# A change to a kernel

A Trainium2 kernel in raw Bass. Each change is traced through the code before it is run; then its result is given, and at the end why.

## The inputs

From the reference program:

~~~python
D_MODEL = 4096
BATCH = 1
SEQ = 256
DEPTH = 1
CHUNK = 64
WINDOW = 128
WIN_CHUNKS = WINDOW // CHUNK
ATTN_HEAD_DIM = 128
ATTN_Q_HEADS = D_MODEL // 256
ATTN_KV_HEADS = ATTN_Q_HEADS // 4
ATTN_WIDTH = ATTN_Q_HEADS * ATTN_HEAD_DIM
KV_WIDTH = ATTN_KV_HEADS * ATTN_HEAD_DIM
HGRN_HEADS = D_MODEL // 256
HGRN_EXPAND = 128
HGRN_HEAD_V = 128
HGRN_WIDTH = HGRN_HEADS * HGRN_EXPAND
HGRN_V_WIDTH = HGRN_HEADS * HGRN_HEAD_V
SPLITS = (ATTN_WIDTH, KV_WIDTH, KV_WIDTH, ATTN_WIDTH,
          HGRN_WIDTH, HGRN_WIDTH, HGRN_V_WIDTH, HGRN_V_WIDTH,
          D_MODEL, D_MODEL)
N_IN = int(sum(SPLITS))
SPLIT_POINTS = tuple(int(p) for p in np.cumsum(SPLITS)[:-1])
EPS = 1e-6
kernel_name = "hybrid_swa_sink_hgrn2_gated_merge"
_drawn_inputs = setup_inputs
def setup_inputs(seed: int = 0) -> dict:
    key = jax.random.key(seed)
    ks = jax.random.split(key, 10)
    f32 = jnp.float32
    x = jax.random.normal(ks[0], (BATCH, SEQ, D_MODEL), f32)
    norm_gain = 1.0 + 0.02 * jax.random.normal(ks[1], (DEPTH, D_MODEL), f32)
    w_in = jax.random.normal(ks[2], (DEPTH, D_MODEL, N_IN), f32) * D_MODEL ** -0.5
    attn_sinks = 0.5 * jax.random.normal(ks[3], (DEPTH, ATTN_Q_HEADS), f32)
    lb_logits = jax.random.normal(ks[4], (DEPTH + 1, HGRN_WIDTH), f32)
    hgrn_norm_gain = 1.0 + 0.02 * jax.random.normal(ks[5], (DEPTH, HGRN_V_WIDTH), f32)
    w_up_attn = jax.random.normal(ks[6], (DEPTH, ATTN_WIDTH, D_MODEL), f32) * ATTN_WIDTH ** -0.5
    w_up_hgrn = jax.random.normal(ks[7], (DEPTH, HGRN_V_WIDTH, D_MODEL), f32) * HGRN_V_WIDTH ** -0.5
    w_out = jax.random.normal(ks[8], (DEPTH, D_MODEL, D_MODEL), f32) * D_MODEL ** -0.5
    final_norm_gain = 1.0 + 0.02 * jax.random.normal(ks[9], (D_MODEL,), f32)
    return {"x": x, "norm_gain": norm_gain, "w_in": w_in, "attn_sinks": attn_sinks,
            "lb_logits": lb_logits, "hgrn_norm_gain": hgrn_norm_gain,
            "w_up_attn": w_up_attn, "w_up_hgrn": w_up_hgrn, "w_out": w_out,
            "final_norm_gain": final_norm_gain}
def setup_inputs(seed=0):
    import zlib
    import numpy as np
    out = dict(_drawn_inputs(seed))
    spreads = {}
    factors = {'norm_gain': 5.871, 'attn_sinks': 8.0, 'hgrn_norm_gain': 8.0, 'final_norm_gain': 2.81}
    for name, (base, spread) in spreads.items():
        noise = np.random.default_rng([zlib.crc32(name.encode()), seed]).standard_normal(out[name].shape)
        drawn = base * np.exp(spread * noise) if base else spread * noise
        out[name] = __import__('jax').numpy.asarray(drawn.astype(out[name].dtype))
    for name, factor in factors.items():
        out[name] = (out[name] * factor).astype(out[name].dtype)
    return out
~~~

## The kernel

This version passes the check below. Parts that the changes do not touch are left out, as marked.

~~~python
from contextlib import ExitStack
import concourse.bass as bass
from concourse import mybir
P = 128
F32 = mybir.dt.float32
F32R = mybir.dt.float32r
U32 = mybir.dt.uint32
ALU = mybir.AluOpType
ACT = mybir.ActivationFunctionType
AX = mybir.AxisListType
AX_X = AX.X
SEQ = 256
# ... lines 13 to 18 left out
GH = 4
# ... lines 20 to 22 left out
BLK = GH * HD
WID = HEADS * HD
UT = WID // P
NB = D // BLK
# ... lines 27 to 32 left out
C_GB = C_GA + D
HALVES = [P // 2 >> i for i in range(7)]
NL = len(HALVES)
INNER = range(1, NL - 1)
L_G = len(INNER)
L_END = L_G + 1
L_X = L_END + 1
SEEN = P + CHUNK
BACK_AT = [P // 2 // m - 1 for m in HALVES]
BACK = list(range(31, -1, -1))
T_LEV = 0
T_DIAG = T_LEV + NL * P // 2
T_AM = T_DIAG + P
T_SCAN = T_AM + P + SEEN
T_ID = T_SCAN + SEQ
T_MEAN = T_ID + P
T_BACK = T_MEAN
T_ALL = T_MEAN + P
X_CUTS = [0, 512, 1536, 2560, D]
SQ = 512
SQ_N = D // SQ
SQ_AT = [4 + 3 * i for i in range(SQ_N)]
FINAL = [0, BLK] + [D - BLK - i * 2 * BLK for i in (2, 1, 0)] + [D]
BY_DVE, BY_ACT = [0, 2, 4], [1, 3]
RING = 4
KEPT = 4
SPLIT = KT - RING - KEPT
WARM = 10
WARM_NEXT = 6
N_HG = GROUPS * 4 * KT
N_KV = N_HG + 2 * KT
N_AT = N_KV + GROUPS * 2 * KT
N_UP = N_AT + 2 * KT
N_UB = N_UP + NB * UT
N_OUT = N_UB + NB * UT
QUADS = 6
SPAN = 5
LEAD = 2
PAIR = [LEAD + SPAN * p + 3 for p in range(QUADS)]
UNITS = LEAD + QUADS * 7
BLOCKS = NB - 1
RAWS = 6
# ... lines 75 to 81 stand in the diff
    return b * UNITS + (k if k < LEAD else LEAD + 7 * ((k - LEAD) // SPAN) + (k - LEAD) % SPAN)
def quad_unit(b, p, i):
    return b * UNITS + LEAD + 7 * p + i
def is_pair(k):
    return k >= LEAD and (k - LEAD) % SPAN >= 3
def spent(b, k):
    if not is_pair(k):
        return plain_unit(b, k) + 1
    p, second = (k - LEAD) // SPAN, (k - LEAD) % SPAN == 4
    return quad_unit(b, p, S_HI if second else S_B11) + 1
LEVEL_ARGS = [22, 23, 24, 25, 26]
SUB = 32
SUBS = P // SUB
HG_TURN = {20: [0], 29: [1], 30: [2, 3], 0: [4], 8: [5, 6, 7], 9: [8, 9, 10], 10: [11, 12, 13], 11: [14, 15]}
B_TURN = {29: [0], 30: [1, 2], 31: [3], 0: [4], 8: [5, 6, 7], 9: [8, 9, 10], 10: [11, 12, 13], 11: [14, 15]}
B_HI_AT = [14, 15, 16, 17]
B_LO_AT = [28, 29, 30, 31]
FIRST_TURN = {17: [0, 1], **{k: [k - 16] for k in range(18, KT)}}
QA_FIRST = {14: [0], 16: [1], 18: [2, 3], 20: [4, 5], 21: [6, 7], 22: [8, 9], 23: [10, 11], 24: [12, 13], 25: [14, 15]}
QA_AT = {10: [0, 1], 11: [2, 3], 12: [4, 5], 14: [6, 7], 15: [8], 16: [9, 10], 17: [11], 19: [12, 13], 20: [14, 15]}
P_AT = {5: [0, 1, 2], 6: [3, 4, 5], 7: [6, 7, 8], 8: [9, 10, 11], 9: [12, 13, 14, 15]}
Y_FROM = 4
MIX_X = {6: 0, 8: 1, 10: 2, 12: 3}
MIX_SUM = {14: 0, 38: 1, 40: 2, 42: 3}
MIX_HI = {44: 0, 45: 1, 46: 2, 47: 3}
MIX_LO = {50: 0, 52: 1, 54: 2, 56: 3}
I_BACK = {14: [0], 16: [1], 20: [2], 31: [3]}
HG_STAGE = 12
HG_COPY = 16
MASK_AT = {13: [0, 1, 2, 3], 17: [4, 5, 6, 7]}
Y_AT = [0, 2] + [GH * (j - 1) for j in range(2, NB)]
def count(base, per=0, it=0):
    def c(k=0, unit=1):
        if isinstance(it, int):
            return (base + per * it + k) // unit
        assert per % unit == 0
        return it * (per // unit) + (base + k) // unit
    return c
def build(nc, x, norm_gain, w_in, attn_sinks, lb_logits, hgrn_norm_gain, w_up_attn, w_up_hgrn,
          w_out, final_norm_gain, tables, out):
    ctx = ExitStack()
    with ctx:
# ... lines 124 to 150 left out
        def at(base, name, shape, dt=F32):
            n = 4
            for s in shape[1:]:
                n *= s
            return nc.alloc_sbuf_tensor_at(name, shape, dt, offset=base), base + n
        a_hi, b1 = at(region_base, "a_hi", [P, UT, SEQ], F32R)
        a_lo, b2 = at(b1, "a_lo", [P, UT, SEQ], F32R)
        b_hi, b3 = at(b2, "b_hi", [P, UT, SEQ], F32R)
        b_lo, _ = at(b3, "b_lo", [P, UT, SEQ], F32R)
        decay, q = at(region_base, "decay", [P, L_X + 1, SEQ])
        at_m, q = at(q, "at_m", [P, TT, P])
        fg, q = at(q, "fg", [P, SEQ])
        kf, q = at(q, "kf", [P, SEQ])
        gl, _ = at(q, "gl", [P, SEQ])
        near, q = at(q, "near", [P, SEQ])
        own_hi, q = at(q, "own_hi", [P, SEQ], F32R)
        own_lo, q = at(q, "own_lo", [P, SEQ], F32R)
        ones, q = at(q, "ones", [P, P], F32R)
        qd, q = at(q, "qd", [P, len(INNER), SEQ // 2])
        cross, q = at(q, "cross", [P, P])
        osq, q = at(q, "osq", [P, TT, P])
        msq, q = at(q, "msq", [P, 8])
        rs, q = at(q, "rs", [P, 8])
        bb, q = at(q, "bb", [P, TT, BLK])
        turn_h, q = at(q, "turn_h", [P, TT, BLK])
        land_h, q = at(q, "land_h", [P, GH, SEQ])
        assert q <= b2
        x_in, q = at(region_base, "x_in", [P, TT, D])
        vrow, q = at(q, "vrow", [80, P])
        lbw, q = at(q, "lbw", [P, 80])
        xr, q = at(region_base, "xr", [P, TT, D])
        fgain, q = at(q, "fgain", [P, D])
        sq_o, q = at(q, "sq_o", [P, BLK])
        raw_g, _ = at(raw_base, "raw_g", [P, RAWS, 2, BLK])
        lo_g, _ = at(raw_base, "lo_g", [P, RAWS, 2, BLK], F32R)
        mixes = []
        q = region_base
        for name in ("sum_e", "dif_f"):
            m_hi, q = at(q, name + "_hi", [P, QUADS, P], F32R)
            m_lo, q = at(q, name + "_lo", [P, QUADS, P], F32R)
            mixes.append((m_hi, m_lo))
        (e_hi, e_lo), (f_hi, f_lo) = mixes
        g_hi, q2 = at(kv_base, "dif_g_hi", [P, QUADS, P], F32R)
        g_lo, _ = at(q2, "dif_g_lo", [P, QUADS, P], F32R)
# ... lines 195 to 202 stand in the diff
        hx2, q = at(q, "hx2", [P, 2, BLK], F32R)
        assert q <= proj_base
        hx3, _ = at(tab_base, "hx3", [P, 2, BLK], F32R)
        proj, _ = at(proj_base, "proj", [P, NB, GH * SEQ])
        kept_hi, q = at(proj_base, "kept_hi", [P, KEPT, BLK], F32R)
        kept_lo, q = at(q, "kept_lo", [P, KEPT, BLK], F32R)
        sq_x, q = at(proj_base, "sq_x", [P, SQ])
        sq_v, q = at(q, "sq_v", [P, SQ])
        warm, q = at(q, "warm", [P, P])
        q = proj_base + 4 * 4 * GH * SEQ
        s_sb, q = at(q, "s_sb", [P, P + SEQ])
        p_t, q = at(q, "p_t", [P, 3, P])
        qw, q = at(q, "qw", [P, SEQ])
        aa, q = at(q, "aa", [P, TT, HD])
        mx, q = at(q, "mx", [P, 8])
        negm, q = at(q, "negm", [P, 8])
        rowsum, q = at(q, "rowsum", [P, 8])
        esink, q = at(q, "esink", [P, 8])
        den, q = at(q, "den", [P, 8])
        rden, q = at(q, "rden", [P, 8])
        turn_a, q = at(q, "turn_a", [P, TT, BLK])
        assert q <= proj_base + 4 * NB * GH * SEQ
        sig_b = k_att[:, :, :].rearrange("p h t -> p (h t)").rearrange("p (t n) -> p t n", t=TT)
        y_row = v_att
        his = [w_hi[:, 0:2, :], w_hi[:, 2:4, :], hx2[:, :, :], hx3[:, :, :]]
        acc = ctx.enter_context(nc.psum_tensor("acc", [P, 2, 2 * BLK], F32))
        lev = ctx.enter_context(nc.psum_tensor("lev", [P, 2 * 512], F32))
        mis = ctx.enter_context(nc.psum_tensor("mis", [P, 512], F32))
        outp = ctx.enter_context(nc.psum_tensor("outp", [P, 512], F32))
        c11, c21, c12, c22 = lev[:, 0:BLK], lev[:, BLK:2 * BLK], mis[:, :], outp[:, :]
        b_p1, b_q6, b_p5, b_p7 = acc[:, 0, 0:BLK], acc[:, 0, BLK:2 * BLK], acc[:, 1, 0:BLK], acc[:, 1, BLK:2 * BLK]
        w_landed = [sem(f"w_landed{i}") for i in range(RING)]
        hi_ready = sem("hi_ready")
        lo_ready = sem("lo_ready")
        pe_done = sem("pe_done")
        tile0_done = sem("tile0_done")
        ident_in, tab_in, vec_in, sink_in = sem("ident_in"), sem("tab_in"), sem("vec_in"), sem("sink_in")
        x_landed = [sem(f"x_landed{i}") for i in range(len(X_CUTS) - 1)]
        eps_set, warm_set = sem("eps_set"), sem("warm_set")
        xsq, xsq_v = sem("xsq"), sem("xsq_v")
        xs_sum, xs_root, xs_rs = sem("xs_sum"), sem("xs_root"), sem("xs_rs")
        x_tr, h_hi_done, h_lo_done = sem("x_tr"), sem("h_hi_done"), sem("h_lo_done")
# ... lines 245 to 265 left out
        g_landed = [sem(f"g_landed{i}") for i in range(RAWS)]
        g_hi_ready, g_lo_ready, unit_done = sem("g_hi_ready"), sem("g_lo_ready"), sem("unit_done")
        t_summed, mix_x_done, mix_summed, mix_hi_done, mix_lo_done = sem("t_summed"), sem("mix_x_done"), sem("mix_summed"), sem("mix_hi_done"), sem("mix_lo_done")
        c_copied, p1_copied, drained, gate_done = sem("c_copied"), sem("p1_copied"), sem("drained"), sem("gate_done")
# ... lines 270 to 292 left out
        def own_table(t, i):
# ... lines 294 to 297 left out
            return blocks.unsqueeze(2).broadcast_to([P, P // 2 // m, m])
# ... lines 299 to 326 left out
        def _(sp):
# ... lines 328 to 374 left out
            def wait_spent(q):
                b, k = q // KT, q % KT
                sp.wait_ge(unit_done, spent(b, k))
                if is_pair(k):
                    sp.wait_ge(t_summed, 4 * (b * QUADS + (k - LEAD) // SPAN + 1))
            gates = w_in_r[:, :, C_GA:C_GA + 2 * D].rearrange("p c (two n) -> p c two n", two=2)
            for j in range(1, NB):
                for k in range(KT):
                    q = (j - 1) * KT + k
                    r = q % RAWS
                    if q >= RAWS:
                        wait_spent(q - RAWS)
                    elif q < RING:
# ... lines 388 to 390 left out
                    sp.dma_start(raw_g[:, r, :, :], gates[:, k, :, j * BLK:(j + 1) * BLK]).then_inc(g_landed[r], 16)
            fgain_rows = final_norm_gain.rearrange("(a d) -> a d", a=1).broadcast_to([P, D])
# ... lines 393 to 396 left out
            for r in range(RING):
                to = (r + SHIFT) % RING
                wait_spent(max(q for q in range(BLOCKS * KT) if q % RAWS == to))
# ... lines 400 to 422 left out
        def _(pe):
# ... lines 424 to 490 left out
            def keep_warm(times):
                for _ in range(times):
# ... lines 493 to 510 left out
            def hgrn_group(n, g, hd, prev_slot, side):
                before = [(i_copied, g), (silu_done, g), (staged, g * 2 + 1), (staged, g * 2 + 2)]
                for b in range(4):
                    free = before[b] if side or b >= 2 else None
                    for k in range(KT):
# ... lines 516 to 521 left out
                        elif b == 0 and k % 2 == 0 and k // 2 + 2 < KT // 2:
# ... lines 523 to 572 left out
            def plain(b, k):
                u, r = plain_unit(b, k), (b * KT + k) % RAWS
# ... lines 575 to 579 left out
                for o, half, tok, _ in meet:
# ... lines 581 to 586 left out
            def products(u, meet, start, stop):
                pe.wait_ge(g_hi_ready, u + 1)
                for o, (l_hi, l_lo), half, _, fresh in meet:
# ... lines 590 to 595 left out
            def quad(b, p):
                k = PAIR[p]
                r1, r2 = (b * KT + k) % RAWS, (b * KT + k + 1) % RAWS
# ... lines 599 to 602 left out
                if p == 0 and b:
                    pe.wait_ge(drained, DRAINS * b)
# ... lines 605 to 610 left out
                products(quad_unit(b, p, S_B11), [(b_p1, a11, 0, lo_g[:, r1, 0, :], True)], start, stop)
                products(quad_unit(b, p, S_T41), [(c21, a22, 0, tlo[:, T4, :], False), (b_p5, d, 1, tlo[:, T1, :], True)], start, stop)
                products(quad_unit(b, p, S_T23), [(b_q6, e, 0, tlo[:, T2, :], True), (b_p7, f, 1, tlo[:, T3, :], True)], start, stop)
# ... lines 614 to 626 left out
            project(count(N_OUT), [(c_copied, 4 * BLOCKS), (drained, DRAINS * BLOCKS)], True)
# ... lines 628 to 654 left out
        def _(act):
            def round_step(n, k, fresh=False, shift=0):
# ... lines 657 to 660 left out
                nc.scalar.activation(w_hi[:, k % RING, :], raw[:, (k // 2 + shift) % RING, k % 2, :], ACT.Copy).then_inc(hi_ready, 1)
            def round_last(n, k):
# ... lines 663 to 666 left out
                elif k >= SPLIT + KEPT:
                    act.wait_ge(pe_done, n(k - RING - KEPT + 1))
                to = kept_hi[:, k - SPLIT, :] if SPLIT <= k < SPLIT + KEPT else w_hi[:, k % RING, :]
                nc.scalar.activation(to, raw[:, (k // 2 + SHIFT) % RING, k % 2, :], ACT.Copy).then_inc(hi_ready, 1)
# ... lines 671 to 677 left out
            def hgrn_epilogue(b, par, n_end, slot, g, first=False):
                if b == 2:
                    act.wait_ge(pe_done, n_end)
                    act.wait_ge(q_turned, g + 1)
                    for t, to in enumerate((rows(slot + 2)[:, 0, :], turn_h[:, 1, :])):
                        m = nc.scalar.activation(to, acc[:, par, t * BLK:(t + 1) * BLK], ACT.Copy, scale=small[:, 8 + t:9 + t])
                    m.then_inc(i_copied, 1)
                elif b == 3:
                    act.wait_ge(pe_done, n_end)
                    scaled(rows(slot + 3), par, ACT.Silu).then_inc(silu_done, 1)
                elif b == 0:
# ... lines 689 to 694 left out
            def hgrn_copy(b, g, slot):
                act.wait_ge(f_turned if b == 0 else q_turned, g + 1)
                nc.scalar.activation(flat(slot + b), land_h[:, :, :].rearrange("p h t -> p (h t)"), ACT.Copy
# ... lines 698 to 706 left out
            def hgrn_side(k, hd, groups, slot, b, last=False):
                if k == 2:
                    act.wait_ge(own_mul, hd(1))
                    nc.scalar.activation(own_hi[:, :], gl[:, :], ACT.Copy).then_inc(own_hi_done, 1)
                if k == 13:
                    act.wait_ge(cross_done, hd(1))
                    nc.scalar.activation(cross[:, :], outp[:, SEQ:SEQ + P], ACT.Copy).then_inc(cross_copied, 1)
# ... lines 714 to 721 left out
                if k == 31 and last:
                    act.wait_ge(bb_tr, b + 1)
                    nc.scalar.activation(b_hi[:, bass.ds(hd(0), 1), :].rearrange("p one t -> p (one t)"), mis[:, 0:SEQ], ACT.Copy,
                                         scale=vec[:, bass.ds(hd(64), 1)]).then_inc(b_hi_done, 1)
            def b_rounded(k, hd):
                if k in B_HI_AT:
                    u = B_HI_AT.index(k)
                    nc.scalar.activation(b_hi[:, bass.ds(hd(u), 1), :].rearrange("p one t -> p (one t)"), land_h[:, u, :], ACT.Copy,
                                         scale=vec[:, bass.ds(hd(u + 64), 1)]).then_inc(b_hi_done, 1)
            def attn_side(k, hd):
# ... lines 732 to 738 left out
                if k == 15:
                    act.wait_ge(aa_tr, hd(1))
                    nc.scalar.activation(a_hi[:, bass.ds(hd(0), 1), :].rearrange("p one t -> p (one t)"), lev[:, 512:512 + SEQ], ACT.Copy
                                         ).then_inc(a_hi_done, 1)
            def attn_load(k, g, qslot, b):
                if k == 12:
                    nc.scalar.activation(qw[:, :], heads(qslot)[:, b, :], ACT.Copy, scale=SCALE).then_inc(qw_done, 1)
# ... lines 746 to 756 left out
            def input_pair(p):
                act.wait_ge(x_tr, p + 1)
                for i in range(2):
                    kt = 2 * p + i
                    m = nc.scalar.activation(h_hi[:, kt, :], spots[p % 4][:, i * SEQ:(i + 1) * SEQ], ACT.Copy, scale=vec[:, kt:kt + 1])
# ... lines 762 to 765 left out
            def hgrn_group(n, hd, g, slot, prev_slot, side, prior=None, first=False):
                for b in range(4):
                    for k in range(KT):
# ... lines 769 to 771 left out
                        if first and b == 0:
# ... lines 773 to 776 left out
                            if k == KT - 4:
                                act.dma_start(sink[:, :], attn_sinks.broadcast_to([P, HEADS])).then_inc(sink_in, 16)
# ... lines 779 to 809 left out
            for b in range(4):
                for k in range(KT):
# ... lines 812 to 816 left out
                    if k == HG_STAGE:
                        if b == 0:
                            hgrn_epilogue(3, 1, n(0), last_set, GROUPS)
                        elif b == 1:
                            act.wait_ge(i_turned, GROUPS)
                            stage(turn_h, 0, n(KT), ACT.Copy)
                        elif b == 2:
                            act.wait_ge(pe_done, n(2 * KT))
                            scaled(v_att, 1, ACT.Copy).then_inc(v_copied, 1)
                        elif b == 3:
                            act.wait_ge(k_turned, 1)
                            stage(turn_h, 0, n(3 * KT), ACT.Copy)
# ... lines 829 to 833 left out
                    elif k >= 16:
                        attn_load(k % 16, 0, 0, 0)
            with hinted(act, GROUPS) as g:
                n = count(N_KV, 2 * KT, g)
                hd = count(-GH, GH, g)
                for b in range(2):
                    for k in range(KT):
# ... lines 841 to 847 left out
                        if k == 7 and b == 1:
                            stage(turn_a, 0, n(KT), ACT.Copy)
                        if k == 25 and b == 1:
                            act.wait_ge(qa_turned, g)
                            nc.scalar.activation(flat((g % 2) * 2), flat(NB - 1), ACT.Copy).then_inc(qa_ready, 1)
# ... lines 853 to 872 left out
            def mix_round(v):
                if v in MIX_HI:
# ... lines 875 to 879 left out
                    nc.scalar.activation(to, mix_x[:, i, :, :], ACT.Copy).then_inc(mix_hi_done, 1)
            def ups(n, v):
                for k in range(UT):
# ... lines 883 to 886 left out
                    if k == 3 and 2 <= v <= NB:
                        act.wait_ge(pe_done, n(0))
                        nc.scalar.activation(flat(v - 1), acc[:, (v - 1) % 2, :], ACT.Copy).then_inc(up_copied, 1)
                    if k == 3 and NB + 2 <= v < 2 * NB - 1:
                        act.wait_ge(pe_done, n(0))
                        nc.scalar.activation(ub[:, v - 1 - NB - 1, :], acc[:, (v - 1) % 2, :], ACT.Copy).then_inc(up_copied, 1)
                    if k == 11 and v == 2 * NB - 1:
                        act.wait_ge(pe_done, n(UT // 2))
                        nc.scalar.activation(ub[:, BLOCKS - 2, :], acc[:, (v - 1) % 2, :], ACT.Copy).then_inc(up_copied, 1)
                    if v >= NB:
                        mix_round((v - NB) * UT + k)
            first_gates(count(N_AT))
            for v in range(2 * NB):
                ups(count(N_UP + v * UT), v)
            def free_hi(u):
                if u == 0:
                    act.wait_ge(pe_done, N_OUT - 2)
                elif u < HIS:
                    act.wait_ge(pe_done, N_OUT)
                else:
                    act.wait_ge(unit_done, u - HIS + 1)
            def round_plain(b, k):
                q, u = b * KT + k, plain_unit(b, k)
                act.wait_ge(g_landed[q % RAWS], (q // RAWS + 1) * 16)
                free_hi(u)
                nc.scalar.activation(his[u % HIS], raw_g[:, q % RAWS, :, :], ACT.Copy).then_inc(g_hi_ready, 1)
            def round_quad(b, p, i):
                u, q = quad_unit(b, p, i), b * KT + PAIR[p]
                if i == S_HI:
                    act.wait_ge(g_landed[(q + 1) % RAWS], ((q + 1) // RAWS + 1) * 16)
                    src, to = raw_g[:, (q + 1) % RAWS, :, :], his[u % HIS]
                elif i == S_B11:
                    act.wait_ge(g_landed[q % RAWS], (q // RAWS + 1) * 16)
                    src, to = raw_g[:, q % RAWS, 0, :], his[u % HIS][:, 0, :]
                else:
                    if i == S_T41:
                        act.wait_ge(t_summed, 4 * (b * QUADS + p + 1))
                    src, to = (tsum[:, 0:2, :] if i == S_T41 else tsum[:, 2:4, :]), his[u % HIS]
                free_hi(u)
                nc.scalar.activation(to, src, ACT.Copy).then_inc(g_hi_ready, 1)
            def keep_x(b):
                act.wait_ge(unit_done, plain_unit(b, KT - 3) + 1)
                act.wait_ge(y_turned, b + 1)
                nc.scalar.activation(gate[:, 1, 1, :], c22, ACT.Copy).then_inc(c_copied, 1)
            def keep_first(b):
                act.wait_ge(unit_done, quad_unit(b, QUADS - 1, S_HI) + 1)
                nc.scalar.activation(gate[:, 0, 0, :], c11, ACT.Copy).then_inc(c_copied, 1)
                nc.scalar.activation(gate[:, 0, 1, :], c12, ACT.Copy).then_inc(c_copied, 1)
# ... lines 935 to 941 stand in the diff
                    m = nc.scalar.activation(gate[:, t, :, :], gate[:, t, :, :], ACT.Sigmoid, scale=small[:, 8 + t:9 + t])
                m.then_inc(gate_done, 1)
            def y_round(j):
                act.wait_ge(y_turned, j + 1)
                nc.scalar.activation(h_hi[:, j * GH:(j + 1) * GH, :], heads(j), ACT.Copy).then_inc(y_hi_done, 1)
            for b in range(BLOCKS):
                for k in range(LEAD):
                    round_plain(b, k)
                    if b == 0 and k == 0:
                        act.wait_ge(pe_done, N_OUT)
                        nc.scalar.activation(ub[:, BLOCKS - 1, :], acc[:, 1, :], ACT.Copy).then_inc(up_copied, 1)
                    if b and k == 0:
                        keep_first(b - 1)
                    if b and k == 1:
                        keep_second(b - 1)
                for p in range(QUADS):
                    for i in range(3):
                        round_plain(b, LEAD + SPAN * p + i)
                    for i in (S_HI, S_B11, S_T41, S_T23):
                        round_quad(b, p, i)
                        if b and p == 0 and i == S_B11:
                            gate_sigmoid(b - 1)
                    if b == BLOCKS - 1 and p in (3, 4):
                        act.wait_ge(unit_done, plain_unit(b, LEAD + SPAN * (p - 2)) + 1)
                        y_round(2 * (p - 3))
                        act.wait_ge(unit_done, quad_unit(b, p - 2, S_T23) + 1)
                        y_round(2 * (p - 3) + 1)
                keep_x(b)
            def project(n, first, a, last=False):
                for b in range(2):
                    for k in range(KT):
                        if first and b == 0 and k in Y_AT[EARLY_Y:]:
                            y_round(Y_AT.index(k))
                        if first and b == 0 and k in (0, 2):
                            act.wait_ge(unit_done, quad_unit(BLOCKS - 1, QUADS - 1, S_HI if k == 0 else S_B11) + 1)
                        if last and b == 1:
                            round_last(lambda i=0, unit=1: n(KT + i, unit), k)
                        else:
                            round_step(n, b * KT + k, shift=SHIFT)
                        if first and b == 0 and k == 1:
                            keep_first(BLOCKS - 1)
                        if first and b == 0 and k == 2:
# ... lines 984 to 1001 left out
            for t in range(TT):
# ... lines 1003 to 1007 left out
                for i in BY_ACT:
                    cols = slice(FINAL[i], FINAL[i + 1])
                    nc.scalar.activation(xr[:, t, cols], xr[:, t, cols], ACT.Copy, scale=small[:, 4 + t:5 + t]).then_inc(fin_s, 1)
        @block.vector
        def _(dve):
            def rest_step(n, k, shift=0):
                dve.wait_ge(hi_ready, n(k + 1))
                nc.vector.tensor_tensor(w_lo[:, k % RING, :], raw[:, (k // 2 + shift) % RING, k % 2, :],
                                        w_hi[:, k % RING, :].bitcast(F32), ALU.subtract).then_inc(lo_ready, 1)
# ... lines 1017 to 1021 left out
            def hgrn_turn(k, dst, done, places):
                for i in places.get(k, []):
                    m = turn_part(dst, turn_h, i)
                    if i == SUBS * SUBS - 1:
                        m.then_inc(done, 1)
            def rest_last(n, k):
# ... lines 1028 to 1030 left out
                nc.vector.tensor_tensor(lo, raw[:, (k // 2 + SHIFT) % RING, k % 2, :], hi.bitcast(F32), ALU.subtract).then_inc(lo_ready, 1)
            def hgrn_ahead(k, hd, f_count, slot, b):
                if k == 18:
# ... lines 1034 to 1036 left out
                    nc.vector.tensor_scalar(fg[:, :], f, oml[:, bass.ds(hd(0), 1)], lb[:, bass.ds(hd(0), 1)], ALU.mult, ALU.add).then_inc(fg_done, 1)
                    dve.wait_ge(fg_done, hd(1))
                    nc.vector.tensor_scalar(kf[:, 0:P], fg[:, 0:P], -1.0, 1.0, ALU.mult, ALU.add)
                    nc.vector.tensor_scalar(kf[:, P:SEQ], backward(fg[:, :]), -1.0, 1.0, ALU.mult, ALU.add).then_inc(kf_done, 1)
                if k == 21:
                    dve.wait_ge(ln_done, hd(1))
                    nc.vector.tensor_tensor_scan(g_view, tab[:, T_SCAN:T_SCAN + SEQ], gl[:, :], 0.0, ALU.mult, ALU.add).then_inc(g_done, 1)
                if k in LEVEL_ARGS:
# ... lines 1045 to 1050 left out
                    mid = gv[:, :, 1, 0:1].broadcast_to([P, SEQ // (2 * m), m])
                    nc.vector.tensor_tensor(dv[:, :, 0, :], mid, gv[:, :, 0, :], ALU.subtract)
                    last = nc.vector.tensor_tensor(dv[:, :, 1, :], gv[:, :, 1, :], mid, ALU.subtract)
                    if i == 4:
                        last.then_inc(dec_args, 1)
                if k == 28:
                    gv = g_view.rearrange("p (c t) -> p c t", t=CHUNK)
                    end = gv[:, :, CHUNK - 1:CHUNK].broadcast_to([P, CHUNKS, CHUNK])
                    nc.vector.tensor_tensor(decay[:, L_END, :].rearrange("p (c t) -> p c t", t=CHUNK), end, gv,
                                            ALU.subtract).then_inc(dec_args, 1)
            def hgrn_side(k, hd, z_count, slot, b, last=False):
# ... lines 1062 to 1067 left out
                if k == 3:
                    dve.wait_ge(own_hi_done, hd(1))
                    nc.vector.tensor_tensor(own_lo[:, :], gl[:, :], own_hi[:, :].bitcast(F32), ALU.subtract).then_inc(own_lo_done, 1)
# ... lines 1071 to 1131 left out
                if k == 31 and last:
                    dve.wait_ge(b_hi_done, hd(1))
                    hi = b_hi[:, bass.ds(hd(0), 1), :].rearrange("p one t -> p (one t)").bitcast(F32)
                    nc.vector.scalar_tensor_tensor(b_lo[:, bass.ds(hd(0), 1), :].rearrange("p one t -> p (one t)"), mis[:, 0:SEQ],
                                                   vec[:, bass.ds(hd(64), 1)], hi, ALU.mult, ALU.subtract).then_inc(b_lo_done, 1)
# ... lines 1137 to 1141 left out
            def b_rest(k, hd):
                if k in B_LO_AT:
                    u = B_LO_AT.index(k)
                    hi = b_hi[:, bass.ds(hd(u), 1), :].rearrange("p one t -> p (one t)").bitcast(F32)
                    nc.vector.scalar_tensor_tensor(b_lo[:, bass.ds(hd(u), 1), :].rearrange("p one t -> p (one t)"), land_h[:, u, :],
                                                   vec[:, bass.ds(hd(u + 64), 1)], hi, ALU.mult, ALU.subtract).then_inc(b_lo_done, 1)
            def attn_side(k, hd, z_count, zslot, b):
                cuts = (slice(0, P), slice(P + SEQ - SEEN, P + SEQ))
                if k == 1:
                    dve.wait_ge(score_done, hd(1))
                    nc.vector.tensor_tensor(s_sb[:, cuts[0]], lev[:, 0:P], tab[:, T_AM:T_AM + P], ALU.add)
                    nc.vector.tensor_tensor(s_sb[:, cuts[1]], lev[:, P:P + SEEN], tab[:, T_AM + P:T_AM + P + SEEN], ALU.add
# ... lines 1154 to 1171 left out
                if k == max(P_AT) + 1:
                    nc.vector.tensor_tensor(den[:, 0:TT], rowsum[:, 0:TT], esink[:, 0:TT], ALU.add).then_inc(den_done, 1)
# ... lines 1174 to 1183 left out
                if k == 15:
                    dve.wait_ge(a_hi_done, hd(1))
                    hi = a_hi[:, bass.ds(hd(0), 1), :].rearrange("p one t -> p (one t)").bitcast(F32)
                    nc.vector.tensor_tensor(a_lo[:, bass.ds(hd(0), 1), :].rearrange("p one t -> p (one t)"), lev[:, 512:512 + SEQ], hi,
                                            ALU.subtract).then_inc(a_lo_done, 1)
# ... lines 1189 to 1199 left out
            def input_pair(p):
                dve.wait_ge(h_hi_done, p + 1)
                for i in range(2):
                    kt = 2 * p + i
                    m = nc.vector.scalar_tensor_tensor(h_lo[:, kt, :], spots[p % 4][:, i * SEQ:(i + 1) * SEQ], vec[:, kt:kt + 1],
                                                       h_hi[:, kt, :].bitcast(F32), ALU.mult, ALU.subtract)
# ... lines 1206 to 1210 left out
            def lower_bound(k):
                if k == 1:
# ... lines 1213 to 1217 left out
                    nc.vector.tensor_tensor(lbw[:, 0:16], l0, lbw[:, 32:48], ALU.subtract)
                    nc.vector.tensor_tensor(lbw[:, 16:32], l1, lbw[:, 32:48], ALU.subtract).then_inc(lb_chain, 1)
                if k == 8:
                    dve.wait_ge(lb_exp, 1)
                    nc.vector.tensor_tensor(lbw[:, 48:64], lbw[:, 0:16], lbw[:, 16:32], ALU.add).then_inc(lb_chain, 1)
# ... lines 1223 to 1227 left out
                    nc.vector.tensor_scalar(oml[:, :], lb[:, :], -1.0, 1.0, ALU.mult, ALU.add).then_inc(lb_ready, 1)
# ... lines 1229 to 1248 left out
            def hgrn_group(n, hd, g, slot, prev_slot, side, prior=None):
                for b in range(4):
                    for k in range(KT):
# ... lines 1252 to 1265 left out
                        if not side and b == 0:
# ... lines 1267 to 1270 left out
                            if k == KT - 4:
                                dve.wait_ge(xsq, SQ_N)
                                dve.wait_ge(xsq_v, SQ_N)
                                for t in range(TT):
                                    nc.vector.tensor_reduce(small[:, 4 + t:5 + t], sums[:, t, :], AX_X, ALU.add).then_inc(xs_sum, 1)
# ... lines 1276 to 1283 left out
                        if not side and b == 1 and k == 0:
                            dve.wait_ge(h_lo_done, KT // 2)
                            nc.vector.memset(at_m[:, :, :], 0.0)
                            nc.vector.tensor_scalar(ones[:, :], ident, 0.0, 1.0, ALU.mult, ALU.add).then_inc(ones_set, 1)
# ... lines 1288 to 1301 left out
                        elif side:
# ... lines 1303 to 1358 left out
            def mix_step(v):
                if v in MIX_X:
# ... lines 1361 to 1364 left out
                    nc.vector.tensor_tensor(mix_x[:, i, :, :], view(h_hi, first).bitcast(F32), view(h_lo, first).bitcast(F32), ALU.add
                                            ).then_inc(mix_x_done, 1)
                if v in MIX_SUM:
                    i = MIX_SUM[v]
                    x22, x21, x11, x12 = (mix_x[:, c, :, :] for c in range(4))
                    if i == 0:
                        dve.wait_ge(mix_x_done, 4)
                        m = nc.vector.tensor_tensor(x22, x22, x21, ALU.subtract)
                    elif i == 1:
                        dve.wait_ge(mix_summed, 1)
                        m = nc.vector.tensor_tensor(x21, x11, x21, ALU.subtract)
                    elif i == 2:
                        dve.wait_ge(mix_summed, 2)
                        m = nc.vector.tensor_tensor(x11, x11, x22, ALU.add)
                    else:
                        dve.wait_ge(mix_summed, 3)
                        m = nc.vector.tensor_tensor(x12, x12, x11, ALU.subtract)
                    m.then_inc(mix_summed, 1)
                if v in MIX_LO:
                    i = MIX_LO[v]
                    dve.wait_ge(mix_hi_done, i + 1)
                    hi = [t1_of(h_hi, PAIR[0]), f_hi[:, :, :], e_hi[:, :, :], g_hi[:, :, :]][i]
                    lo = [t1_of(h_lo, PAIR[0]), f_lo[:, :, :], e_lo[:, :, :], g_lo[:, :, :]][i]
                    nc.vector.tensor_tensor(lo, mix_x[:, i, :, :], hi.bitcast(F32), ALU.subtract).then_inc(mix_lo_done, 1)
            def ups(n, v):
                for k in range(UT):
                    rest_step(n, k)
                    if v == 1 and k == 3:
                        dve.wait_ge(pe_done, n(0))
                        dve.wait_ge(sig_a_done, 1)
                        nc.vector.tensor_tensor(flat(0), flat(0), acc[:, 0, :], ALU.mult).then_inc(ya_done, 1)
                    if v == NB + 1 and k == 3:
                        add_b(n(0))
                    if v > NB:
                        i = (v - NB - 1) * UT + k - Y_FROM
                        if i == 0:
                            dve.wait_ge(y_done, 1)
                        if 0 <= i < SUBS * SUBS:
                            turn_y(0, y_row, i)
                    if v >= NB:
                        mix_step((v - NB) * UT + k)
            def add_b(n_end):
                dve.wait_ge(pe_done, n_end)
                dve.wait_ge(sig_b_done, 1)
                sb_flat = sig_b[:, :, :].rearrange("p t n -> p (t n)")
                nc.vector.tensor_tensor(sb_flat, sb_flat, acc[:, 0, :], ALU.mult).then_inc(yb_part, 1)
                dve.wait_ge(yb_part, 1)
                dve.wait_ge(ya_done, 1)
                nc.vector.tensor_tensor(y_row[:, :, :].rearrange("p t n -> p (t n)"), flat(0), sb_flat, ALU.add).then_inc(y_done, 1)
            first_gates(count(N_AT))
            for v in range(2 * NB):
                ups(count(N_UP + v * UT), v)
            def rest_plain(b, k):
                u, r = plain_unit(b, k), (b * KT + k) % RAWS
                dve.wait_ge(g_hi_ready, u + 1)
# ... lines 1420 to 1437 stand in the diff
                    m = nc.vector.tensor_tensor(tsum[:, T4, :], tsum[:, T2, :], b21, ALU.add)
                m.then_inc(t_summed, 1)
            def rest_quad(b, p, i):
                u, q = quad_unit(b, p, i), b * KT + PAIR[p]
                dve.wait_ge(g_hi_ready, u + 1)
                if i == S_HI:
                    dve.wait_ge(t_summed, 4 * (b * QUADS + p + 1))
                    r = (q + 1) % RAWS
                    src, to, hi = raw_g[:, r, :, :], lo_g[:, r, :, :], his[u % HIS]
                elif i == S_B11:
                    r = q % RAWS
                    src, to, hi = raw_g[:, r, 0, :], lo_g[:, r, 0, :], his[u % HIS][:, 0, :]
                else:
                    part = slice(0, 2) if i == S_T41 else slice(2, 4)
# ... lines 1452 to 1483 stand in the diff
                up_b = ub[:, b, :].rearrange("p (t n) -> p t n", t=TT)
                if i == 0:
                    dve.wait_ge(gate_done, b + 1)
                    nc.vector.tensor_tensor(gate[:, :, 0, :], gate[:, :, 0, :], up_a, ALU.mult).then_inc(ya_done, 1)
                elif i == 1:
                    nc.vector.tensor_tensor(gate[:, :, 1, :], gate[:, :, 1, :], up_b, ALU.mult).then_inc(yb_part, 1)
                else:
                    dve.wait_ge(ya_done, b + 2)
                    dve.wait_ge(yb_part, b + 2)
                    nc.vector.tensor_tensor(gate[:, :, 0, :], gate[:, :, 0, :], gate[:, :, 1, :], ALU.add).then_inc(y_done, 1)
            def y_rest(j):
                dve.wait_ge(y_hi_done, j + 1)
                nc.vector.tensor_tensor(h_lo[:, j * GH:(j + 1) * GH, :], heads(j),
                                        h_hi[:, j * GH:(j + 1) * GH, :].bitcast(F32), ALU.subtract).then_inc(y_lo_done, 1)
            def turn_gate(b, i):
                if i == 0:
                    dve.wait_ge(y_done, b + 2)
                turn_y(b + 1, gate[:, :, 0, :], i)
            dve.wait_ge(up_copied, 2 * BLOCKS)
            for b in range(BLOCKS):
                for k in range(LEAD):
                    rest_plain(b, k)
                if b:
                    for i in (0, 1, 2):
                        drain(b - 1, i)
                for p in range(QUADS):
# ... lines 1510 to 1519 stand in the diff
                        if b and p == 2 and i == 0:
                            gated(b - 1, 2)
                        if b and (p > 2 or p == 2 and i > 0):
                            first, many = ((i - 1) * 2, 2) if p == 2 else (4 * (p - 2) + (0, 2, 3)[i], (2, 1, 1)[i])
                            for t in range(first, first + many):
# ... lines 1525 to 1531 stand in the diff
                    for i in (S_HI, S_B11, S_T41, S_T23):
                        rest_quad(b, p, i)
                    if b == BLOCKS - 1 and p in (4, 5):
                        y_rest(2 * (p - 4))
                        y_rest(2 * (p - 4) + 1)
            def residual(i, par, n_end):
                cols = bass.ds(i * BLK, BLK)
                for t in range(TT):
                    if t == 0:
                        dve.wait_ge(tile0_done, i + 1)
                    else:
                        dve.wait_ge(pe_done, n_end)
                    came = lev[:, :] if par == 2 else acc[:, par, :]
                    nc.vector.tensor_tensor(xr[:, t, cols], xr[:, t, cols], came[:, t * BLK:(t + 1) * BLK], ALU.add
                                            ).then_inc(res_done, 1)
            def apply_gain(i):
                dve.wait_ge(rsq_done, i * 2 + 2)
                cols = bass.ds(i * BLK, BLK)
                gv = fgain[:, cols].unsqueeze(1).broadcast_to([P, TT, BLK])
                nc.vector.tensor_tensor(xr[:, :, cols], xr[:, :, cols], gv, ALU.mult).then_inc(gained, 1)
            def project(n, first, a, last=False):
                for b in range(2):
                    for k in range(KT):
                        if first and b == 0 and k in Y_AT[EARLY_Y:]:
                            y_rest(Y_AT.index(k))
                        if last and b == 1:
                            rest_last(lambda i=0, unit=1: n(KT + i, unit), k)
                        else:
                            rest_step(n, b * KT + k, shift=SHIFT)
                        if first and b == 0:
                            if 1 <= k <= DRAINS:
                                drain(BLOCKS - 1, k - 1)
                            if k in (11, 12, 13):
                                gated(BLOCKS - 1, k - 11)
                            if 14 <= k < 22:
                                turn_gate(BLOCKS - 1, 2 * (k - 14))
                                turn_gate(BLOCKS - 1, 2 * (k - 14) + 1)
                        if not (first and b == 0):
                            if k == 3:
                                dve.wait_ge(xr_in[(b - 1) % 2], (a(b - 1, 2) + 1) * 32)
                                residual(a(b - 1), 2 if first else (b - 1) % 2, n(b * KT))
# ... lines 1573 to 1581 left out
            for t in range(TT):
# ... lines 1583 to 1586 left out
                nc.vector.tensor_tensor(xr[:, t, last], xr[:, t, last], acc[:, 1, t * BLK:(t + 1) * BLK], ALU.add).then_inc(res_done, 1)
                dve.wait_ge(rsq_done, (NB - 1) * 2 + t + 1)
                nc.vector.tensor_reduce(small[:, t:t + 1], ssq[:, t, :], AX_X, ALU.add).then_inc(fs_sum, 1)
# ... lines 1590 to 1634 left out
~~~

## The check

Each version is built for the chip and then run in the instruction-level simulator with its race detector on. The run must end, and the outputs must be finite and agree with the reference within bounds. A version can fail by a data race, a semaphore race, a deadlock, NaN or inf, wrong values, a read of memory that it has not written, or a refusal by the build. The simulator fills memory that was never written with NaN and refuses most reads of bytes that still belong to an earlier tile.

## Change 1, to the kernel above

~~~diff
--- before.py
+++ after.py
@@ -75,7 +75,7 @@
 HIS = 4
 S_HI, S_B11, S_T41, S_T23 = 3, 4, 5, 6
 T4, T1, T2, T3 = 0, 1, 2, 3
-DRAINS = 8
+DRAINS = 6
 EARLY_Y = 4
 SHIFT = 2
 def plain_unit(b, k):
@@ -195,8 +195,8 @@
         ub, q = at(q, "ub", [P, BLOCKS, TT * BLK])
         mix_x, _ = at(region_base + 20 * 1024, "mix_x", [P, 4, QUADS, P])
         gate, q = at(q, "gate", [P, TT, 2, BLK])
-        p1, q = at(q, "p1", [P, BLK])
-        vv, q = at(q, "vv", [P, BLK])
+        p1_vv, q = at(q, "p1_vv", [P, 2, BLK])
+        p1, vv = p1_vv[:, 0, :], p1_vv[:, 1, :]
         tsum, q2 = at(q, "tsum", [P, 4, BLK])
         tlo, q = at(q, "tlo", [P, 4, BLK], F32R)
         assert q == q2
@@ -935,7 +935,7 @@
             def keep_second(b):
                 act.wait_ge(unit_done, quad_unit(b, QUADS - 1, S_T41) + 1)
                 nc.scalar.activation(gate[:, 1, 0, :], c21, ACT.Copy).then_inc(c_copied, 1)
-                nc.scalar.activation(p1[:, :], b_p1, ACT.Copy).then_inc(p1_copied, 1)
+                nc.scalar.activation(p1, b_p1, ACT.Copy).then_inc(p1_copied, 1)
             def gate_sigmoid(b):
                 act.wait_ge(drained, DRAINS * (b + 1))
                 for t in range(TT):
@@ -1420,18 +1420,18 @@
                 nc.vector.tensor_tensor(lo_g[:, r, :, :], raw_g[:, r, :, :], his[u % HIS].bitcast(F32), ALU.subtract).then_inc(g_lo_ready, 1)
             def sum_tiles(b, p, which):
                 q, gi = b * KT + PAIR[p], b * QUADS + p
-                b11, b12 = raw_g[:, q % RAWS, 0, :], raw_g[:, q % RAWS, 1, :]
                 b21, b22 = raw_g[:, (q + 1) % RAWS, 0, :], raw_g[:, (q + 1) % RAWS, 1, :]
                 if which == T1:
                     dve.wait_ge(g_landed[q % RAWS], (q // RAWS + 1) * 16)
+                    dve.wait_ge(g_landed[(q + 1) % RAWS], ((q + 1) // RAWS + 1) * 16)
                     if gi:
                         dve.wait_ge(unit_done, quad_unit((gi - 1) // QUADS, (gi - 1) % QUADS, S_T23) + 1)
-                    m = nc.vector.tensor_tensor(tsum[:, T1, :], b11, b12, ALU.add)
-                elif which == T3:
-                    dve.wait_ge(g_landed[(q + 1) % RAWS], ((q + 1) // RAWS + 1) * 16)
-                    m = nc.vector.tensor_tensor(tsum[:, T3, :], b12, b22, ALU.add)
-                elif which == T2:
-                    dve.wait_ge(t_summed, 4 * gi + 1)
+                    step = (q + 1) % RAWS - q % RAWS
+                    seconds = raw_g[:, q % RAWS::step, 1, :][:, 0:2, :]
+                    nc.vector.tensor_tensor(tsum[:, T1:T3 + 1:T3 - T1, :], raw_g[:, q % RAWS, :, :], seconds, ALU.add).then_inc(t_summed, 2)
+                    return
+                if which == T2:
+                    dve.wait_ge(t_summed, 4 * gi + 2)
                     m = nc.vector.tensor_tensor(tsum[:, T2, :], tsum[:, T1, :], b22, ALU.add)
                 else:
                     dve.wait_ge(t_summed, 4 * gi + 3)
@@ -1452,32 +1452,28 @@
                     src, to, hi = tsum[:, part, :], tlo[:, part, :], his[u % HIS]
                 nc.vector.tensor_tensor(to, src, hi.bitcast(F32), ALU.subtract).then_inc(g_lo_ready, 1)
             def drain(b, i):
-                g11, g12, g21, g22 = gate[:, 0, 0, :], gate[:, 0, 1, :], gate[:, 1, 0, :], gate[:, 1, 1, :]
+                g11, g21 = gate[:, 0, 0, :], gate[:, 1, 0, :]
                 done = DRAINS * b
                 if i == 0:
                     dve.wait_ge(p1_copied, b + 1)
                     dve.wait_ge(unit_done, quad_unit(b, QUADS - 1, S_T23) + 1)
-                    m = nc.vector.tensor_tensor(vv[:, :], b_q6, p1[:, :], ALU.subtract)
+                    m = nc.vector.tensor_tensor(vv, b_q6, p1, ALU.subtract)
                 elif i == 1:
                     dve.wait_ge(c_copied, 4 * b + 4)
                     m = nc.vector.tensor_tensor(g11, b_p1, g11, ALU.add)
                 elif i == 2:
                     dve.wait_ge(drained, done + 1)
-                    m = nc.vector.tensor_tensor(p1[:, :], vv[:, :], b_p7, ALU.subtract)
+                    m = nc.vector.tensor_tensor(p1, vv, b_p7, ALU.subtract)
                 elif i == 3:
-                    dve.wait_ge(drained, done + 1)
-                    m = nc.vector.tensor_tensor(vv[:, :], vv[:, :], b_p5, ALU.subtract)
+                    dve.wait_ge(drained, done + 3)
+                    m = nc.vector.tensor_tensor(g21, g21, p1, ALU.subtract)
                 elif i == 4:
-                    dve.wait_ge(drained, done + 3)
-                    m = nc.vector.tensor_tensor(g21, g21, p1[:, :], ALU.subtract)
-                elif i == 5:
-                    m = nc.vector.tensor_tensor(p1[:, :], p1[:, :], b_p5, ALU.subtract)
-                elif i == 6:
                     dve.wait_ge(drained, done + 4)
-                    m = nc.vector.tensor_tensor(g12, g12, vv[:, :], ALU.add)
+                    both = b_p5.unsqueeze(1).broadcast_to([P, 2, BLK])
+                    m = nc.vector.tensor_tensor(p1_vv[:, :, :], p1_vv[:, :, :], both, ALU.subtract)
                 else:
-                    dve.wait_ge(drained, done + 6)
-                    m = nc.vector.tensor_tensor(g22, g22, p1[:, :], ALU.add)
+                    dve.wait_ge(drained, done + 5)
+                    m = nc.vector.tensor_tensor(gate[:, ::-1, 1, :], gate[:, ::-1, 1, :], p1_vv[:, :, :], ALU.add)
                 m.then_inc(drained, 1)
             def gated(b, i):
                 up_a = flat(b + 1).rearrange("p (t n) -> p t n", t=TT)
@@ -1510,10 +1506,10 @@
                     for i in range(3):
                         rest_plain(b, LEAD + SPAN * p + i)
                         if b and p == 0 and i == 0:
-                            for d in (3, 4):
+                            for d in (3,):
                                 drain(b - 1, d)
                         if b and p == 0 and i == 1:
-                            for d in (5, 6, 7):
+                            for d in (4, 5):
                                 drain(b - 1, d)
                         if b and p == 1 and i < 2:
                             gated(b - 1, i)
@@ -1525,7 +1521,6 @@
                                 turn_gate(b - 1, t)
                         if i == 1:
                             sum_tiles(b, p, T1)
-                            sum_tiles(b, p, T3)
                         if i == 2:
                             sum_tiles(b, p, T2)
                             sum_tiles(b, p, T4)
~~~

### Trace

1. Hunks in order.
 - `DRAINS` goes from 8 to 6, which touches every wait on `drained`.
 - `p1` and `vv`, each [P, BLK], become halves 0 and 1 of `p1_vv` [P, 2, BLK].
 - `keep_second` writes `p1` as an access pattern.
 - `sum_tiles`: T1 and T3 become one `tensor_tensor` that raises `t_summed` by 2. T2 waits for `4 * gi + 2`.
 - `drain`: the two subtractions of `b_p5` merge, and so do the additions into g12 and g22. Waits are renumbered.
 - In the block loop the drains run as (0,1,2), (3), (4,5), and the call `sum_tiles(b, p, T3)` goes.

2. Layout. The old pair took 2 × 2048 bytes per partition, in the order p1, vv. `p1_vv` takes 4096 bytes at the same base, p1 first. `gate` before it and `tsum` after it keep their addresses, so `assert q == q2` sees the same numbers. `p1` is first written by `keep_second` and `vv` by drain 0, each before any read.

3. Operands of the merged sum. With T1 = 1 and T3 = 3 the output slice is `1:4:2`, rows 1 and 3. The first input is `raw_g[:, q % RAWS, :, :]`, that is (b11, b12). The second must be (b12, b22).
 - b = 0, p = 0: q = 5, so slot 5 and then slot 0. `step` is 0 − 5 = −5, and `5::-5` over six slots gives 5 and 0, two entries.
 - b = 0, p = 1: q = 10, slot 4, step 1; `4::1` gives 4 and 5.
 - b = 0, p = 5: q = 30, slot 0, step 1; six entries, cut to 0 and 1 by `[:, 0:2, :]`.
 - b = 1, p = 0: q = 37, slots 1 and 2. Last block b = 6, p = 5: q = 222, slots 0 and 1.
 
 Taking half 1 gives b12 from the first slot and b22 from the second. Row 1 becomes b11 + b12 and row 3 becomes b12 + b22, the old T1 and T3.

4. Is the pattern legal? Each operand has partitions in dim 0, then two rows of 512 fp32. The slot step is 1024 elements, or −5120 for the wrap, and the output step is 1024. The SBUF page of the Trainium skill gives `step_elem` 16 bits, and −5120 fits. The wrap stays inside the tensor, at slots 5 and 0. All inputs start at partition 0, so the two-quadrant hazard does not arise. Input and output element counts are 1024 each.

5. Waits of the merged sum. It reads both slots and waits for both `g_landed` counts: for q = 5, slot 5 at 16 and slot 0 at (6 // 6 + 1) × 16 = 32. Could the added early wait block? The removed T3 call stood directly after T1 at `i == 1` with the same wait, so the vector queue stops at the same place. The load for q = 6 needs `wait_spent(0)`, a LEAD unit, which does not depend on the sums.

6. Overwriting `tsum`. Rows 1 and 3 of the previous quad are read in the rounding of S_T41 and S_T23 and in the matching rests. The wait on `unit_done` for the previous S_T23 stands before the merged write, and that unit's products follow both the rounding and the rest. Row 3 needs no separate wait.

7. `t_summed` for gi = 0: merged sum 0 to 2, T2 waits 2 and makes 3, T4 waits 3 and makes 4. For gi = 7: 28, 30, 31, 32. The last, gi = 41, ends at 168. Printed outside readers wait for `4 * (b * QUADS + ... + 1)`, which is still the completed total. Could an increment of 2 be refused? The Trainium skill lists compute semaphores as incremented by 1, without naming a check on a larger value. The printed `then_inc` takes an explicit amount and no printed line limits it. The counts are consistent with one update by 2; acceptance by the builder remains a small doubt.

8. Drain arithmetic, old against new. Drain 0 gives v = q6 − p1; drain 2 gives p = v − p7. The old code then made v − p5 and p − p5, and added the former to g12 and the latter to g22. New drain 4 subtracts `b_p5` from (p1, vv). New drain 5 uses `gate[:, ::-1, 1, :]`, whose first row is t = 1 (g22) and second t = 0 (g12). So g22 gets p and g12 gets v. The reversed order matches `p1_vv`.

9. Drain waits with done = 0. Drain 0 makes 1, drain 1 makes 2, and drain 2 waits 1 before overwriting p1 and makes 3. Drain 3 waits 3, so p1 is complete when read, and makes 4. Drain 4 waits 4, so drain 3's read of p1 is finished and vv is long finished; it makes 5. Drain 5 waits 5 and makes 6. For b = 6 the range is 36 to 42. The removed `done + 6` wait belonged to the old separate p1 update, now inside drain 4. Because `drained` is raised only by this queue, each awaited total identifies its prefix.

10. ScalarE copies feeding these. g12 and g22 are written by `keep_first` and `keep_x`, g21 by `keep_second`: four increments of `c_copied` per block. Drain 1 waits `4 * b + 4` ahead of drains 3 and 5 on the same queue, so the merged g12/g22 addition is covered.

11. PSUM. `b_p5` is `acc[:, 1, 0:BLK]`, one full bank of 512 fp32. Drain 4 reads it through a stride-0 row dimension and has `p1_vv` in SBUF as its other input, hence one PSUM input, which VectorE may take. TensorE rewrites the `acc` banks only after `pe.wait_ge(drained, DRAINS * b)` at quad 0: 6 for b = 1, reached only when drain 5 completes. The plain units before it meet the c accumulators; their body is left out and unchanged.

12. Next use of p1. `keep_second(b)` waits for unit S_T41 of the last quad in block b, which lies behind TensorE's `drained >= 6b`. Drain 5 of block b − 1 has therefore finished reading `p1_vv`.

13. Placement. For b ≥ 1 drains 4 and 5 run at p = 0, i = 1, where 5, 6, 7 ran. `gate_sigmoid` waits 6(b) after its S_B11 rounding, and VectorE reaches both drains without that sigmoid. Last block: `1 <= k <= DRAINS` issues drains 0 to 5 at k = 1 to 6, where the old ones ended at k = 8. The final `project` waits for 42 and receives 42. `gated` at k = 11 still waits `gate_done`. The ScalarE sigmoid call there is left out, but its function uses `DRAINS`.

14. Weighing. Values, counts and buffer reuse all close. The riskiest new access is the wrapped read `raw_g[:, 5::-5, 1, :]`, closed by the two `g_landed` waits and the bounds 5 and 0; second is the reversed `gate` row order, which pairs correctly with `p1_vv`. What remains is acceptance of negative steps and of an increment by 2, against which no printed line speaks. The forecast is a pass.

Verdict before the run: it passes the check (chance of passing: 88 in 100).

### Result

The version passed the check. It also gave the right result on a Trainium2 chip.

## Why change 1 passed

A near version read memory that it had not written, or went out of bounds:

~~~text
RuntimeError: Attempt to read data for sbuf tensor p1_vv_87 (id: 62) accessed memory that's potentially conflicting with
  - p1_88 (line 155, 
~~~

From that version to this one:

~~~diff
--- before.py
+++ after.py
@@ -196,7 +196,6 @@
         mix_x, _ = at(region_base + 20 * 1024, "mix_x", [P, 4, QUADS, P])
         gate, q = at(q, "gate", [P, TT, 2, BLK])
-        p1_vv, _ = at(q, "p1_vv", [P, 2, BLK])
-        p1, q = at(q, "p1", [P, BLK])
-        vv, q = at(q, "vv", [P, BLK])
+        p1_vv, q = at(q, "p1_vv", [P, 2, BLK])
+        p1, vv = p1_vv[:, 0, :], p1_vv[:, 1, :]
         tsum, q2 = at(q, "tsum", [P, 4, BLK])
         tlo, q = at(q, "tlo", [P, 4, BLK], F32R)
@@ -937,5 +936,5 @@
                 act.wait_ge(unit_done, quad_unit(b, QUADS - 1, S_T41) + 1)
                 nc.scalar.activation(gate[:, 1, 0, :], c21, ACT.Copy).then_inc(c_copied, 1)
-                nc.scalar.activation(p1[:, :], b_p1, ACT.Copy).then_inc(p1_copied, 1)
+                nc.scalar.activation(p1, b_p1, ACT.Copy).then_inc(p1_copied, 1)
             def gate_sigmoid(b):
                 act.wait_ge(drained, DRAINS * (b + 1))
@@ -1459,5 +1458,5 @@
                     dve.wait_ge(p1_copied, b + 1)
                     dve.wait_ge(unit_done, quad_unit(b, QUADS - 1, S_T23) + 1)
-                    m = nc.vector.tensor_tensor(vv[:, :], b_q6, p1[:, :], ALU.subtract)
+                    m = nc.vector.tensor_tensor(vv, b_q6, p1, ALU.subtract)
                 elif i == 1:
                     dve.wait_ge(c_copied, 4 * b + 4)
@@ -1465,8 +1464,8 @@
                 elif i == 2:
                     dve.wait_ge(drained, done + 1)
-                    m = nc.vector.tensor_tensor(p1[:, :], vv[:, :], b_p7, ALU.subtract)
+                    m = nc.vector.tensor_tensor(p1, vv, b_p7, ALU.subtract)
                 elif i == 3:
                     dve.wait_ge(drained, done + 3)
-                    m = nc.vector.tensor_tensor(g21, g21, p1[:, :], ALU.subtract)
+                    m = nc.vector.tensor_tensor(g21, g21, p1, ALU.subtract)
                 elif i == 4:
                     dve.wait_ge(drained, done + 4)
~~~

The easiest place to break was the merged subtraction, `nc.vector.tensor_tensor(p1_vv[:, :, :], p1_vv[:, :, :], both, ALU.subtract)`. It reads bytes that `keep_second` (p1) and drains 0 and 2 (vv, then p1) wrote.

The line that keeps it right is `p1, vv = p1_vv[:, 0, :], p1_vv[:, 1, :]`: one allocated tensor, with the short names only views of it. The near version placed `p1_vv` at the same offset as separate `p1` and `vv` tensors. Its message says that a read of `p1_vv` touched memory potentially conflicting with `p1`. The reading instruction is not named. It is likely drain 4, the first read through `p1_vv`. That most reads of bytes written under another tensor's name are refused comes from the message and the check's description.

Order holds as well. Drain 4 waits for `done + 4`, so drain 3 has read p1. Drain 5 waits for `done + 5`. TensorE waits for `DRAINS * b` before it rewrites the `acc` banks, and `DRAINS` matches the six increments. The merged sum waits for both `g_landed` slots, and its increment of 2 takes T2's wait to `4 * gi + 2`. The reversed `gate` rows pair g22 with p1 and g12 with vv.

The trace in hindsight. The forecast was right. Steps 8 and 9 decided the values and the order of the drains, and steps 3, 5 and 7 the merged sum. Step 2 records p1 and vv as written before any read, and step 1 records them as halves of `p1_vv`. Neither says that sharing one allocated tensor is what makes the joint read acceptable, and step 14 ranks the wrapped slot read as riskiest instead. The result settles both doubts left open in steps 7 and 14: negative steps and an increment by 2 were accepted by the build and the simulator, and the separate chip run gave the right result. Step 13 noted that the last sigmoid call is left out. The near version on a chip: not run.

To carry over. When two buffers are merged so that one instruction covers both, check that each read, and the last write of its bytes before it, go through views of one allocated tensor, not through a second tensor placed at the same offset. Then recount the waits and the total that the removed instructions used to raise.
